# A change to a kernel

A Trainium2 kernel in raw Bass. Each change is traced through the code before it is run; then its result is given, and at the end why.

## The inputs

From the reference program:

~~~python
D_MODEL = 1024
BATCH = 1
SEQ = 1024
DEPTH = 1
PLE_DIM = 256
N_HEADS = 16
N_KV_HEADS = 2
HEAD_DIM = 64
GROUP = N_HEADS // N_KV_HEADS
ATTN_WIDTH = N_HEADS * HEAD_DIM
KV_WIDTH = N_KV_HEADS * HEAD_DIM
CONV_WIDTH = D_MODEL
CONV_KERNEL = 31
WINDOW = 128
BLOCK = 128
ROPE_DIM = HEAD_DIM // 4
ROPE_THETA = 500000.0
N_BRANCH = 2
EPS = 1e-6
MAX_POS_OFFSET = 1024
COL_SIZES = (CONV_WIDTH, CONV_WIDTH, CONV_WIDTH,
             ATTN_WIDTH, KV_WIDTH, KV_WIDTH, ATTN_WIDTH,
             D_MODEL, D_MODEL)
IN_WIDTH = sum(COL_SIZES)
kernel_name = "hybrid_conformer_conv_swa_sink_gated_merge"
_drawn_inputs = setup_inputs
def setup_inputs(seed: int = 0) -> dict:
    key = jax.random.key(seed)
    ks = jax.random.split(key, 20)
    f32 = jnp.float32
    x = jax.random.normal(ks[0], (BATCH, SEQ, D_MODEL), f32)
    p = jax.random.normal(ks[1], (DEPTH, BATCH, SEQ, PLE_DIM), f32)
    offsets = jax.random.randint(ks[2], (BATCH, 1), 0, MAX_POS_OFFSET, dtype=jnp.int32)
    positions = offsets + jnp.arange(SEQ, dtype=jnp.int32)[None, :]
    w_in = jax.random.normal(ks[3], (DEPTH, D_MODEL, IN_WIDTH), f32) * D_MODEL ** -0.5
    ln_pre = 1.0 + 0.05 * jax.random.normal(ks[4], (DEPTH, D_MODEL), f32)
    ln_post = 1.0 + 0.05 * jax.random.normal(ks[5], (DEPTH, D_MODEL), f32)
    w_dw = jax.random.normal(ks[6], (DEPTH, CONV_KERNEL, CONV_WIDTH), f32) * CONV_KERNEL ** -0.5
    b_dw = 0.02 * jax.random.normal(ks[7], (DEPTH, CONV_WIDTH), f32)
    conv_ln_g = 1.0 + 0.05 * jax.random.normal(ks[8], (DEPTH, CONV_WIDTH), f32)
    conv_ln_b = 0.02 * jax.random.normal(ks[9], (DEPTH, CONV_WIDTH), f32)
    w_pw = jax.random.normal(ks[10], (DEPTH, CONV_WIDTH, CONV_WIDTH), f32) * CONV_WIDTH ** -0.5
    sinks = 0.5 * jax.random.normal(ks[11], (DEPTH, N_HEADS), f32)
    w_br_conv = jax.random.normal(ks[12], (DEPTH, CONV_WIDTH, D_MODEL), f32) * CONV_WIDTH ** -0.5
    w_br_attn = jax.random.normal(ks[13], (DEPTH, ATTN_WIDTH, D_MODEL), f32) * ATTN_WIDTH ** -0.5
    w_out = jax.random.normal(ks[14], (DEPTH, D_MODEL, D_MODEL), f32) * D_MODEL ** -0.5
    w_ple_gate = jax.random.normal(ks[15], (DEPTH, D_MODEL, D_MODEL), f32) * D_MODEL ** -0.5
    w_ple_proj = jax.random.normal(ks[16], (DEPTH, PLE_DIM, D_MODEL), f32) * PLE_DIM ** -0.5
    return {"x": x, "p": p, "positions": positions, "w_in": w_in, "ln_pre": ln_pre,
            "ln_post": ln_post, "w_dw": w_dw, "b_dw": b_dw, "conv_ln_g": conv_ln_g,
            "conv_ln_b": conv_ln_b, "w_pw": w_pw, "sinks": sinks, "w_br_conv": w_br_conv,
            "w_br_attn": w_br_attn, "w_out": w_out, "w_ple_gate": w_ple_gate,
            "w_ple_proj": w_ple_proj}
def setup_inputs(seed=0):
    import zlib
    import numpy as np
    out = dict(_drawn_inputs(seed))
    spreads = {}
    factors = {'conv_ln_b': 4.323, 'sinks': 8.0}
    for name, (base, spread) in spreads.items():
        noise = np.random.default_rng([zlib.crc32(name.encode()), seed]).standard_normal(out[name].shape)
        drawn = base * np.exp(spread * noise) if base else spread * noise
        out[name] = __import__('jax').numpy.asarray(drawn.astype(out[name].dtype))
    for name, factor in factors.items():
        out[name] = (out[name] * factor).astype(out[name].dtype)
    return out
~~~

## The kernel

This version passes the check below. Parts that the changes do not touch are left out, as marked.

~~~python
from contextlib import ExitStack
import concourse.bass as bass
from concourse import mybir
F32 = mybir.dt.float32
F32R = mybir.dt.float32r
I32 = mybir.dt.int32
U32 = mybir.dt.uint32
ALU = mybir.AluOpType
ACT = mybir.ActivationFunctionType
AX_X = mybir.AxisListType.X
P = 128
D = 1024
S = 1024
KT = D // P
HALF = 512
PLE_KT = 2
# ... lines 17 to 19 left out
NB = S // P
HD = 64
# ... lines 22 to 30 left out
D0 = 50
# ... lines 32 to 34 left out
H0 = 82
I0 = 98
TILES = 114
WTILES = 98
PLE_STEPS = 2
FIRST = PLE_KT * P
# ... lines 41 to 45 left out
def build(nc, dram):
    with ExitStack() as ctx:
        def sem(name):
            return ctx.enter_context(nc.semaphore(name))
        KB = 1024
        start = (nc.sbuf_base + 31) // 32 * 32
        RA, RB, RC, RD, RE = (start + 32 * KB * j for j in range(5))
        W = start + 160 * KB
        G = W + 24 * KB
        def at(name, shape, dt, offset):
            return nc.alloc_sbuf_tensor_at(name, [P] + shape, dt, offset=offset)
        h_hi = at("h_hi", [KT, S], F32R, RA)
        h_lo = at("h_lo", [KT, S], F32R, RB)
        ple_out = at("ple_out", [KT, S], F32, RB)
        conv = at("conv", [KT, S], F32, RC)
        qo = at("qo", [KT, S], F32, RD)
        p_raw = at("p_raw", [PLE_KT, S], F32, RD)
        p_hi = at("p_hi", [PLE_KT, S], F32R, RD + 8 * KB)
# ... lines 64 to 69 stand in the diff
        sin_t = at("sin_t", [S], F32, RE + 16 * KB)
        rtmp = at("rtmp", [S], F32, RE + 20 * KB)
        v_t = at("v_t", [S], F32, RE + 24 * KB)
        k_raw = at("k_raw", [S], F32, RE + 28 * KB)
        probs = [at(f"probs{g}", [HEADS // 2, P], F32, RE + KB * (24, 12)[g]) for g in range(2)]
        pt_all = at("pt_all", [2, HALF], F32, RE + 16 * KB)
        pt_prev = at("pt_prev", [2, HALF], F32, RE + 20 * KB)
        vstep = at("vstep", [NB - 1, P], F32, RE + 28 * KB)
        o_hi = at("o_hi", [KT, S], F32R, RE)
# ... lines 79 to 84 left out
        m_hi = at("m_hi", [KT, S], F32R, RB)
        m_lo = at("m_lo", [KT, S], F32R, RA)
        wout = at("wout", [KT, S], F32, RC)
        x1_hi = at("x1_hi", [KT, S], F32R, RE)
        x1_lo = at("x1_lo", [KT, S], F32R, RD)
        result = at("result", [KT, S], F32, RA)
        ple_all = at("ple_all", [KT, S], F32, RB)
        w_raw = at("w_raw", [2, KT * P], F32, W)
        w_hi = at("w_hi", [2, KT * P], F32R, W + 8 * KB)
        w_lo = at("w_lo", [2, KT * P], F32R, W + 16 * KB)
        tanh_t = at("tanh_t", [S], F32, G)
        diag = at("diag", [NB, P], F32, G)
        diag_ln = at("diag_ln", [NB, P], F32, G + 4 * KB)
        x_ring = at("x_ring", [4, HALF], F32, G + 4 * KB)
        ring = at("ring", [2, S], F32, G + 4 * KB)
        work = at("work", [S], F32, G + 12 * KB)
        square = at("square", [HALF], F32, G + 14 * KB)
        sums = at("sums", [S], F32, G + 16 * KB)
        ident = at("ident", [P], F32, G + 20 * KB)
        ones = at("ones", [P], F32, G + 20 * KB + 512)
# ... lines 105 to 116 left out
        psg = ctx.enter_context(nc.psum_tensor("psg", [P, 2, S], F32))
        psb = ctx.enter_context(nc.psum_tensor("psb", [P, 4, HALF], F32))
        consts_loaded = sem("consts_loaded")
        masks_loaded = sem("masks_loaded")
        w_first_loaded = sem("w_first_loaded")
        w_first_hi = sem("w_first_hi")
# ... lines 123 to 131 stand in the diff
        ps_free = [sem("ps_free0"), sem("ps_free1")]
        spilled = [sem("spilled0"), sem("spilled1")]
        ple_spilled = [sem(f"ple_spilled{k}") for k in range(KT)]
        gate_loaded = [sem("gate_loaded0"), sem("gate_loaded1")]
        tanh_ready = sem("tanh_ready")
# ... lines 137 to 141 left out
        p_hi_ready = sem("p_hi_ready")
        p_lo_ready = sem("p_lo_ready")
        ang_ready = sem("ang_ready")
        sin_ready = sem("sin_ready")
        sq_ready = sem("sq_ready")
        sq_used = sem("sq_used")
# ... lines 148 to 152 left out
        bcast_done = sem("bcast_done")
        full_ready = sem("full_ready")
# ... lines 155 to 186 left out
        XT, PT, WALL, COLS, CONST, POS, SINKS, OUT = (dram[n] for n in (
            "xT", "pT", "weights", "cols", "masks", "positions", "sinks_b", "outT"))
        GATES, PLE = dram["gates"], dram["ple"]
        banks01 = psb[:, 0:2, :].rearrange("p b s -> p (b s)")
# ... lines 191 to 195 left out
        def col(name, k):
            return cols[:, k + COL[name]:k + COL[name] + 1]
        class Chain:
# ... lines 199 to 204 left out
                self.eng.wait_ge(self.s, self.base + self.n)
            def enter(self, i, per, first=0):
                self.before, self.per = self.base + self.n, per
                self.base, self.n = (i - first) * per + self.before, 0
            def leave(self, times):
# ... lines 210 to 216 stand in the diff
            return (2 * m, 2 * m + 1) if m < KT // 2 else ()
        def norm_beside(m):
            return ((0,), (1, 2), (3,), (4, 5), (6,), (7,), (), ())[m]
        block = ctx.enter_context(nc.Block())
        @block.sync
        def _(sp):
            def load_weights(step, slot, need=None):
# ... lines 224 to 245 stand in the diff
                with sp.Fori(0, KT // 2) as i:
                    for j in range(2):
                        load_weights(i * 2 + (tiles + PLE_STEPS + j), j, i * 2 + (first + j + 1))
            def store(h, m):
                sp.wait_ge(out_ready[h], m + 1)
                sp.dma_start(OUT[:, m, h * HALF:(h + 1) * HALF],
                             result[:, m, h * HALF:(h + 1) * HALF]).then_inc(stored, 16)
# ... lines 253 to 256 left out
            sp.wait_ge(stored, 16 * 2 * KT)
        @block.tensor
        def _(pe):
            def product(slot, rhs_hi, rhs_lo, ready=None, kts=KT, wslot=0, wk=0, halves=(0, 1), beside=None):
                for k in range(kts):
                    if beside is not None:
                        beside(k)
                    if ready is not None:
                        pe.wait_ge(lo_ready, ready + k + 1)
                    passes = ((w_hi, rhs_hi), (w_lo, rhs_hi), (w_hi, rhs_lo))
                    for n, (w, r) in enumerate(passes):
                        for h in halves:
                            mm = nc.tensor.matmul(psg[:, slot, h * HALF:(h + 1) * HALF],
# ... lines 270 to 273 left out
            def first_pair():
                order = [(0, 0)] + [(slot, k - slot) for k in range(1, KT - 2) for slot in range(2)]
                order += [(0, KT - 2), (0, KT - 1)] + [(1, k) for k in range(KT - 3, KT)]
                for slot, k in order:
# ... lines 278 to 282 left out
                    for n, (w, r) in enumerate(((w_hi, h_hi), (w_lo, h_hi), (w_hi, h_lo))):
                        for h in range(2):
                            mm = nc.tensor.matmul(psg[:, slot, h * HALF:(h + 1) * HALF], w[:, slot, k * P:(k + 1) * P],
                                                  r[:, k, h * HALF:(h + 1) * HALF],
                                                  start=(k == 0 and n == 0), stop=(k == KT - 1 and n == 2))
                    if k == KT - 1:
                        mm.then_inc(tile_done, 1)
            def tile(a2, j, rhs_hi, rhs_lo, ready=None, halves=(0, 1), beside=None):
                pe.wait_ge(w_lo_ready, a2 * 2 + (j + PLE_STEPS + 1))
                pe.wait_ge(ps_free[j], a2 + 4)
                product(j, rhs_hi, rhs_lo, ready, wslot=j, halves=halves, beside=beside)
# ... lines 294 to 297 left out
            def late_pair(first, rhs_hi, rhs_lo, ready, half):
                cols_h = slice(half * HALF, (half + 1) * HALF)
                order = [(0, k) for k in range(KT - 1)] + [(1, 0), (1, 1), (1, 2), (0, KT - 1)]
                order += [(1, k) for k in range(3, KT)]
                for slot, k in order:
                    if k == 0:
                        pe.wait_ge(w_lo_ready, first + slot + PLE_STEPS + 1)
                        pe.wait_ge(ps_free[slot], first // 2 + 4)
                    if slot == 0:
                        pe.wait_ge(lo_ready, ready + k + 1)
                    for n, (w, r) in enumerate(((w_hi, rhs_hi), (w_lo, rhs_hi), (w_hi, rhs_lo))):
                        mm = nc.tensor.matmul(psg[:, slot, cols_h], w[:, slot, k * P:(k + 1) * P], r[:, k, cols_h],
# ... lines 310 to 323 stand in the diff
                pe.wait_ge(ready, count)
                for c in blocks:
# ... lines 326 to 356 stand in the diff
            ple_tile(1)
            ple_tile(2)
            pe.wait_ge(ps_free[0], 1)
            ple_tile(3)
# ... lines 361 to 372 stand in the diff
            def turn_values(k):
                if k != 1:
                    return
                pe.wait_ge(ps_free[1], 4 + V_TILE // 2 + 1)
                for c in range(NB):
                    mm = nc.tensor.transpose(psb[:, 2 + c // 4, (c % 4) * P:(c % 4 + 1) * P], v_t[:, c * P:(c + 1) * P], ident[:])
                mm.then_inc(v_turned, 1)
            tile(Q0 // 2, 0, h_hi, h_lo)
            tile(Q0 // 2, 1, h_hi, h_lo, beside=turn_values)
            pairs(Q0 + 2, C0, h_hi, h_lo)
            def scores(p, jp):
# ... lines 384 to 392 left out
                for j2 in range(2):
                    for par in range(2):
                        rows = slice(par * HD, par * HD + HD)
                        lo = P if n == 0 else 0
                        mm = nc.tensor.matmul(psb[:, 2 * jp + par, j2 * 2 * P + lo:(j2 + 1) * 2 * P],
# ... lines 398 to 400 left out
            def turn(p, jp):
# ... lines 402 to 408 left out
                for h in range(4):
                    mm = nc.tensor.transpose(turn_bank[:, h * P:(h + 1) * P], probs[g][:, 4 * jp + h, :], ident[:])
                mm.then_inc(turned, 1)
            def outputs(p, jp):
# ... lines 413 to 421 left out
                for par in range(2):
                    mm = nc.tensor.matmul(out_bank[par * HD:(par + 1) * HD, jp * 2 * P:(jp + 1) * 2 * P], vkeys[:, n, gs],
# ... lines 424 to 430 left out
            def attention(p):
                n, h = divmod(p, 2)
                t = C0 + n
                half = slice(h * HALF, (h + 1) * HALF)
# ... lines 435 to 447 left out
                for k in range(KT):
                    if k in (1, 4) and p > 0:
                        turn(p - 1, k // 4)
                    for m, (w, r) in enumerate(((w_hi, h_hi), (w_lo, h_hi), (w_hi, h_lo))):
                        mm = nc.tensor.matmul(psg[:, 0, half], w[:, t % 2, k * P:(k + 1) * P], r[:, k, half],
                                              start=(k == 0 and m == 0), stop=(k == KT - 1 and m == 2))
                mm.then_inc((half_done, tile_done)[h], 1)
# ... lines 455 to 462 left out
            def conv_mean(k):
# ... lines 464 to 466 left out
                for h in range(2):
                    mm = nc.tensor.matmul(psb[:, h, :], ones[:], sums[:, h * HALF:(h + 1) * HALF], start=True, stop=True)
                mm.then_inc(mean_done, 1)
            outputs(2 * NB - 2, 0)
            outputs(2 * NB - 2, 1)
            pe.wait_ge(half_free, NB)
            pe.wait_ge(ps_free[1], D0 // 2 + 4)
            tile(D0 // 2, 0, h_hi, h_lo, beside=attention_end)
            pe.wait_ge(o_ready, 2 * NB)
# ... lines 476 to 491 stand in the diff
        def _(pool):
            own = Chain(pool, pool_own)
            nc.gpsimd.memset(ones[:], 1.0).then_inc(init_done, 1)
            own.step(nc.gpsimd.memset(expo[:], -0.5))
            pool.wait_ge(init_done, 1)
            own.wait()
            own.step(nc.gpsimd.tensor_tensor(rstd[:], ones[:, 0:NB], expo[:], ALU.pow))
            def rsqrt(n, c=slice(0, NB)):
# ... lines 500 to 506 stand in the diff
            own.wait()
            nc.gpsimd.tensor_scalar(cos_t[:], cos_t[:], -2.0, 1.0, ALU.mult, ALU.add).then_inc(trig_ready, 1)
# ... lines 509 to 523 stand in the diff
                act.wait_ge(tile_done, a2 * 2 + (j + KT + 1))
            def read_out(a2, j):
                act.wait_ge(ps_free[j], a2 + 5)
            def split_high(dst, k, src, scale=1.0):
                settled()
# ... lines 529 to 590 stand in the diff
                product_done(a2, 0)
                act.wait_ge(ps_free[1], i * 2 + 3)
                nc.scalar.activation(tanh_t[:], psg[:, 0, :], ACT.Tanh, scale=0.5).then_inc(ps_free[0], 1)
                high(a2, 2)
                high(a2, 3)
                product_done(a2, 2)
                if not first:
                    act.wait_ge(spilled[0], i * 16)
                nc.scalar.activation(ring[:, 0, :], psg[:, 0, :], ACT.Tanh, scale=0.5).then_inc(ps_free[0], 1)
# ... lines 600 to 605 left out
                nc.scalar.activation(ring[:, 1, :], psg[:, 1, :], ACT.Tanh, scale=0.5).then_inc(ps_free[1], 1)
# ... lines 607 to 667 left out
            def gate_half(p):
                n, h = divmod(p, 2)
                half = slice(h * HALF, (h + 1) * HALF)
# ... lines 671 to 712 left out
            def square_conv(c):
# ... lines 714 to 716 left out
                nc.scalar.activation(ring[:, c % 2, :], conv[:, c, :], ACT.Square).then_inc(sq_made, 1)
            for m in range(KT):
                a2, j = (D0 + m) // 2, m % 2
                product_done(a2, j)
                act.wait_ge(full_ready, m + KT)
                nc.scalar.activation(tanh_t[:], psg[:, j, :], ACT.Tanh, scale=0.5).then_inc(tanh_ready, 1)
                high(a2, j + 2)
                act.wait_ge(full_ready, m + (KT + 1))
# ... lines 725 to 728 left out
            def load_gate(r, slot, a2):
                act.wait_ge(ps_free[slot], a2 + 4)
                act.dma_start(ring[:, slot, :], GATES[:, r, :]).then_inc(gate_loaded[slot], 16)
            def norm_tanh(k):
                act.wait_ge(ln_scaled, k + 1)
                if k >= 2:
                    act.wait_ge(ln_full, k - 1)
                nc.scalar.activation((tanh_t, work)[k % 2][:], conv[:, k, :], ACT.Tanh, bias=half_b[:, k:k + 1],
                                     scale=half_g[:, k:k + 1]).then_inc(ln_tanh, 1)
# ... lines 738 to 744 stand in the diff
                if m == 0:
                    act.wait_ge(tile_done, E0 + KT)
                for k in norm_beside(m):
                    norm_tanh(k)
# ... lines 749 to 753 left out
            with act.Fori(0, KT // 2) as i:
# ... lines 755 to 761 left out
            with act.Fori(0, KT // 2) as i:
                a2 = i + G0 // 2
                for j in range(2):
# ... lines 765 to 767 left out
                    act.wait_ge(full_ready, m + (2 * KT + 1))
# ... lines 769 to 773 left out
            def w_out_tile(a2, j, m, h):
                half = slice(h * HALF, (h + 1) * HALF)
# ... lines 776 to 781 left out
            def x1_high(h, k):
                half = slice(h * HALF, (h + 1) * HALF)
# ... lines 784 to 787 left out
            def gate_tile(a2, j, m, h, more=True):
                half = slice(h * HALF, (h + 1) * HALF)
# ... lines 790 to 800 left out
            for m in range(KT):
# ... lines 802 to 804 left out
                if m == 1:
                    for k in (0, KT // 2):
                        act.dma_start(ple_all[:, k:k + KT // 2, :], PLE[:, k:k + KT // 2, :]).then_inc(ple_loaded, 16)
# ... lines 808 to 813 left out
        def _(dve):
            own = Chain(dve, vec)
            stt = nc.vector.scalar_tensor_tensor
            def product_done(a2, j):
                dve.wait_ge(tile_done, a2 * 2 + (j + KT + 1))
            def low(step, slot):
                dve.wait_ge(w_hi_ready, step + 1)
                nc.vector.tensor_tensor(w_lo[:, slot, :], w_raw[:, slot, :], w_hi[:, slot, :].bitcast(F32),
                                        ALU.subtract).then_inc(w_lo_ready, 1)
            def tile_low(t):
                low(t + PLE_STEPS, t % 2)
            def split_low(dst, hi, k, src, count, scale=1.0):
                dve.wait_ge(hi_ready, count)
                stt(dst[:, k, :], src, scale, hi[:, k, :].bitcast(F32), ALU.mult, ALU.subtract).then_inc(lo_ready, 1)
# ... lines 828 to 877 stand in the diff
            own.step(nc.vector.tensor_scalar(cos_t[:], v_t[:], cols[:, COL_INV:COL_INV + 1], None, ALU.mult))
            own.wait()
            own.step(nc.vector.tensor_scalar(sin_t[:], cos_t[:], 0.15915494309189535, MAGIC, ALU.mult, ALU.add))
            own.wait()
            own.step(nc.vector.tensor_scalar(sin_t[:], sin_t[:], MAGIC, None, ALU.subtract))
            tile_low(2)
            for part in TWO_PI:
                own.wait()
                own.step(stt(cos_t[:], sin_t[:], -part, cos_t[:], ALU.mult, ALU.add))
            own.wait()
            nc.vector.tensor_scalar(cos_t[:], cos_t[:], 3.1415925, -3.1415925, ALU.min, ALU.max).then_inc(ang_ready, 1)
            dve.wait_ge(tile_done, KT)
            nc.vector.memset(u[0][:, 0:PAD], 0.0)
            nc.vector.memset(u[1][:, 0:PAD], 0.0).then_inc(conv_done, 1)
            def conv_input(i):
# ... lines 893 to 896 left out
                stt(u[i % 2][:, PAD:], tanh_t[:], 1.0, psg[:, 1, :], ALU.add, ALU.mult).then_inc(ps_free[1], 1)
            def add_to_mean(i):
                dve.wait_ge(conv_done, i + 2)
                dve.wait_ge(csum_done, i + 1)
                nc.vector.tensor_tensor(sums[:], sums[:], conv[:, i, :], ALU.add).then_inc(csum_done, 1)
            def conv_steps():
                for i in range(KT):
                    def tap(j):
                        return cols[:, COL_TAPS + i * TAPS + j:COL_TAPS + i * TAPS + j + 1]
                    acc, src = conv[:, i, :], u[i % 2]
# ... lines 907 to 999 left out
            def gate_half(p):
                n, h = divmod(p, 2)
                half = slice(h * HALF, (h + 1) * HALF)
# ... lines 1003 to 1013 left out
            nc.vector.tensor_tensor(vstep[:], vkeys[:, 0:NB - 1, :], vkeys[:, 1:NB, :], ALU.subtract).then_inc(vstep_ready, 1)
# ... lines 1015 to 1028 left out
            mask_turned(2 * NB - 1, 0)
            mask_turned(2 * NB - 1, 1)
            def centre(c):
                dve.wait_ge(mean_done, 1)
                stt(conv[:, c, :], banks01, -1.0 / D, conv[:, c, :], ALU.mult, ALU.add).then_inc(centred, 1)
            def add_to_variance(c):
                dve.wait_ge(sq_made, c + 1)
                dve.wait_ge(var_summed, c + 1)
                nc.vector.tensor_tensor(sums[:], sums[:], ring[:, c % 2, :], ALU.add).then_inc(var_summed, 1)
            own.wait()
# ... lines 1039 to 1046 stand in the diff
                dve.wait_ge(ps_free[j], a2 + 5)
                nc.vector.tensor_tensor(qo[:, m, :], qo[:, m, :], work[:], ALU.mult).then_inc(full_ready, 1)
                if m < KT // 2:
                    centre(2 * m)
                    centre(2 * m + 1)
                split_low(o_lo, o_hi, m, qo[:, m, :], m + (KT + 1), 0.5)
                if m < KT // 2:
# ... lines 1054 to 1060 stand in the diff
                own.step(nc.vector.tensor_scalar(conv[:, k, :], conv[:, k, :], col("ln_g", k), col("ln_b", k), ALU.mult, ALU.add))
                own.wait()
                stt(conv[:, k, :], (tanh_t, work)[k % 2][:], 1.0, conv[:, k, :], ALU.add, ALU.mult).then_inc(ln_full, 1)
            def c_low(k):
                split_low(c_lo, c_hi, k, conv[:, k, :], k + (2 * KT + 1), 0.5)
# ... lines 1066 to 1068 left out
            for m in range(KT):
# ... lines 1070 to 1080 left out
                stt(merged[:, m, :], ring[:, j, :], 1.0, psg[:, j, :], ALU.add, ALU.mult).then_inc(ps_free[j], 1)
                tile_low(E0 + m + 2)
            c_low(KT - 1)
            with dve.Fori(0, KT // 2) as i:
                for j in range(2):
# ... lines 1086 to 1088 left out
                    nc.vector.tensor_tensor(work[:], psg[:, j, :], ring[:, j, :], ALU.mult).then_inc(ps_free[j], 1)
                    low(i * 2 + (j + F0 + 2 + PLE_STEPS), j)
                    split_low(y_lo, y_hi, m, work[:], m + (3 * KT + 1), 0.5)
            with dve.Fori(0, KT // 2) as i:
                for j in range(2):
                    m = i * 2 + j
                    gate(i + G0 // 2, j, i + 9)
                    dve.wait_ge(full_ready, m + 2 * KT)
                    stt(work[:], ring[:, j, :], 1.0, psg[:, j, :], ALU.add, ALU.mult).then_inc(ps_free[j], 1)
                    dve.wait_ge(ps_free[j], i + (G0 // 2 + 5))
                    nc.vector.tensor_tensor(merged[:, m, :], merged[:, m, :], work[:], ALU.add).then_inc(full_ready, 1)
                    low(i * 2 + (j + G0 + 2 + PLE_STEPS), j)
                    split_low(m_lo, m_hi, m, merged[:, m, :], m + (4 * KT + 1), 0.5)
            own.step(nc.vector.memset(sums[:], 0.0))
            own.wait()
            def add_square(a2, j, m, h):
                half = slice(h * HALF, (h + 1) * HALF)
                dve.wait_ge(ps_free[j], a2 + 5)
                dve.wait_ge(sq_used, m + (h + 1) * KT)
# ... lines 1108 to 1114 stand in the diff
                nc.vector.tensor_tensor(wout[:, k, half], wout[:, k, half], x_ring[:, k % 4, :], ALU.add).then_inc(full_ready, 1)
            def x1_low(h, k):
                half = slice(h * HALF, (h + 1) * HALF)
                dve.wait_ge(hi_ready, (5 + h) * KT + k + 1)
                nc.vector.tensor_tensor(x1_lo[:, k, half], wout[:, k, half], x1_hi[:, k, half].bitcast(F32),
                                        ALU.subtract).then_inc(lo_ready, 1)
# ... lines 1121 to 1125 left out
            def gate_tiles(h, ms):
                half = slice(h * HALF, (h + 1) * HALF)
                for m in ms:
                    dve.wait_ge(ps_free[m % 2], (I0 + h * KT + m) // 2 + 5)
                    own.step(stt(result[:, m, half], result[:, m, half], 1.0, ple_all[:, m, half], ALU.add, ALU.mult))
                own.wait()
                for m in ms:
                    stt(result[:, m, half], result[:, m, half], 0.5, wout[:, m, half], ALU.mult, ALU.add).then_inc(out_ready[h], 1)
            with dve.Fori(0, KT // 2) as i:
                for j in range(2):
                    add_square(i + H0 // 2, j, i * 2 + j, 0)
# ... lines 1137 to 1151 stand in the diff
            for m in range(KT):
                if m < KT - 2:
                    tile_low(I0 + KT + m + 2)
                if early_gates(m):
                    gate_tiles(0, early_gates(m))
                gate_tiles(1, (m,))
SHAPES = {"xT": [P, KT, S], "pT": [P, PLE_KT, S], "weights": [P, PLE_STEPS + WTILES, KT * P], "cols": [P, NCOL],
          "masks": [P, 3, P], "positions": [P, S], "sinks_b": [P, HEADS]}
def kernel(x, p, positions, w_in, ln_pre, ln_post, w_dw, b_dw, conv_ln_g, conv_ln_b,
# ... lines 1161 to 1169 left out
    first = np.stack([glu, val, gconv, gattn], axis=2).reshape(P, 4 * KT, KT * P)
# ... lines 1171 to 1180 left out
    part, free = np.arange(P)[:, None], np.arange(P)[None, :]
# ... lines 1182 to 1192 left out
    dram = {n: nc.dram_tensor(n, SHAPES[n], mybir.dt.from_np(a.dtype), kind="ExternalInput").ap() for n, a in arrays.items()}
    dram["gates"] = nc.dram_tensor("gates", [P, 3 * KT, S], F32, kind="Internal").ap()
    dram["ple"] = nc.dram_tensor("ple", [P, KT, S], F32, kind="Internal").ap()
    dram["outT"] = nc.dram_tensor("outT", [P, KT, S], F32, kind="ExternalOutput").ap()
# ... lines 1197 to 1200 left out
~~~

## The check

Each version is built for the chip and then run in the instruction-level simulator with its race detector on. The run must end, and the outputs must be finite and agree with the reference within bounds. A version can fail by a data race, a semaphore race, a deadlock, NaN or inf, wrong values, a read of memory that it has not written, or a refusal by the build. The simulator fills memory that was never written with NaN and refuses most reads of bytes that still belong to an earlier tile. The race detector takes semaphore waits and drains, with what follows from them, as order. Queue order serves between TensorE's matmuls and transposes, except in the row-tile case below; on another engine it does not order a compute instruction's write after an earlier compute instruction's read, whatever the distance. It also counts as data races, when nothing orders them, two engines on one PSUM bank and 32-partition quadrant, reads included; two matmuls from different row tiles of one tiling mode into one bank and quadrant; and two Pool instructions in which different Q7 cores both read or both write the same 16 partitions, the cores being counted from each operand's start partition. A wait on an engine's compute instruction covers its earlier compute instructions. Most reads of SBUF or PSUM bytes last written under another tensor's name are refused, padding included.

## Change 1, to the kernel above

~~~diff
--- before.py
+++ after.py
@@ -64,6 +64,9 @@
         p_lo = at("p_lo", [PLE_KT, S], F32R, RD + 16 * KB)
         u_size = (4 * (PAD + S) + 31) // 32 * 32
         u = [at(f"u{j}", [PAD + S], F32, RD + 32 * KB - u_size * (2 - j)) for j in range(2)]
+        wp_raw = at("wp_raw", [PLE_STEPS, KT * P], F32, RE)
+        wp_hi = at("wp_hi", [PLE_STEPS, KT * P], F32R, RE + 8 * KB)
+        wp_lo = at("wp_lo", [PLE_STEPS, KT * P], F32R, RE + 16 * KB)
         kdup = at("kdup", [2, S], F32, RE)
         vkeys = at("vkeys", [NB, P], F32, RE + 8 * KB)
         cos_t = at("cos_t", [S], F32, RE + 12 * KB)
@@ -123,9 +126,10 @@
         w_first_lo = sem("w_first_lo")
         ple_free = sem("ple_free")
         pos_loaded = sem("pos_loaded")
-        p_loaded = [sem("p_loaded0"), sem("p_loaded1")]
+        p_loaded = [sem(f"p_loaded{n}") for n in range(3)]
         x_loaded = [sem(f"x_loaded{k}") for k in range(KT)]
         w_loaded = [sem("w_loaded0"), sem("w_loaded1")]
+        wp_loaded = [sem("wp_loaded0"), sem("wp_loaded1")]
         w_hi_ready = sem("w_hi_ready")
         w_lo_ready = sem("w_lo_ready")
         tile_done = sem("tile_done")
@@ -210,7 +214,11 @@
                 assert self.n == self.per, (self.n, self.per)
                 self.base, self.n = self.before + self.per * times, 0
         def ple_slot(t):
-            return (0, 1, None, 0, 1, None, 0, 1)[t]
+            return (0, 1, None, 0, 1, None, 0, None)[t]
+        def ple_freed(t):
+            slot = ple_slot(t)
+            return ple_free if slot is None else ps_free[slot]
+        P_PARTS = ((0, slice(0, HALF)), (0, slice(HALF, S)), (1, slice(0, S)))
         def x1_beside(m):
             return ((), (0, 1), (2,), (3,), (4,), (5,), (6,), (7,))[m]
         def early_gates(m):
@@ -224,22 +232,31 @@
                 if need is not None:
                     sp.wait_ge(w_lo_ready, need)
                 sp.dma_start(w_raw[:, slot, :], WALL[:, step, :]).then_inc(w_loaded[slot], 16)
-            sp.dma_start(w_raw[:, 0, 0:FIRST], WALL[:, 0, 0:FIRST]).then_inc(w_first_loaded, 16)
-            for k in range(PLE_KT):
-                sp.dma_start(p_raw[:, k, :], PT[:, k, :]).then_inc(p_loaded[k], 16)
-            sp.dma_start(w_raw[:, 0, FIRST:], WALL[:, 0, FIRST:]).then_inc(w_loaded[0], 16)
+            sp.dma_start(wp_raw[:, 0, 0:FIRST], WALL[:, 0, 0:FIRST]).then_inc(w_first_loaded, 16)
+            sp.dma_start(wp_raw[:, 0, FIRST:], WALL[:, 0, FIRST:]).then_inc(wp_loaded[0], 16)
             for k in range(4):
                 sp.dma_start(conv[:, k, :], XT[:, k, :]).then_inc(x_loaded[k], 16)
-            load_weights(1, 1)
+            sp.dma_start(wp_raw[:, 1, :], WALL[:, 1, :]).then_inc(wp_loaded[1], 16)
             for k in range(4, KT):
                 sp.dma_start(conv[:, k, :], XT[:, k, :]).then_inc(x_loaded[k], 16)
             sp.dma_start(ident[:], CONST[:, 0, :]).then_inc(consts_loaded, 16)
             sp.dma_start(cols[:], COLS).then_inc(consts_loaded, 16)
+            load_weights(PLE_STEPS, 0)
+            load_weights(PLE_STEPS + 1, 1)
             sp.dma_start(upper[:], CONST[:, 1, :]).then_inc(masks_loaded, 16)
             sp.dma_start(upper_q[:], CONST[:, 2, :]).then_inc(masks_loaded, 16)
             sp.dma_start(sinks[:], SINKS).then_inc(masks_loaded, 16)
             sp.dma_start(k_raw[:].bitcast(I32), POS).then_inc(pos_loaded, 16)
-            with sp.Fori(0, H0 // 2) as i:
+            def spill_ple(t):
+                sp.wait_ge(ple_freed(t), (1, 1, 1, 2, 4, 2, 4, 3)[t])
+                sp.dma_start(PLE[:, t, :], ple_out[:, t, :]).then_inc(ple_spilled[t], 16)
+            for t in range(6):
+                spill_ple(t)
+            load_weights(PLE_STEPS + 2, 0, PLE_STEPS + 1)
+            load_weights(PLE_STEPS + 3, 1, PLE_STEPS + 2)
+            spill_ple(6)
+            spill_ple(7)
+            with sp.Fori(2, H0 // 2) as i:
                 for j in range(2):
                     load_weights(i * 2 + (PLE_STEPS + j), j, i * 2 + (j + 1))
             for first, tiles in ((H0, H0), (H0 + KT, H0), (I0, H0 + KT), (I0 + KT, H0 + KT)):
@@ -310,14 +327,14 @@
                                               start=(k == 0 and n == 0), stop=(k == KT - 1 and n == 2))
                     if k == KT - 1:
                         mm.then_inc(tile_done, 1)
-            def norm_pair(first, rhs_hi, rhs_lo, ready, half, n):
-                blocks = (range(NB // 2), range(NB // 2, NB))[n - 3]
+            def norm_pair(first, rhs_hi, rhs_lo, ready, half, h):
+                blocks = (range(NB // 2), range(NB // 2, NB))[h]
                 def sum_squares(k):
                     if k == 4:
-                        mean_square(sq_used, (n - 1) * KT, blocks)
+                        mean_square(sq_used, (h + 2) * KT, blocks)
                 def roots(k):
                     if k == 1:
-                        broadcast(n, (n - 3,))
+                        broadcast(h + 4, (h,))
                 tile(first // 2, 0, rhs_hi, rhs_lo, ready, (half,), sum_squares)
                 tile(first // 2, 1, rhs_hi, rhs_lo, None, (half,), roots)
             def mean_square(ready, count, blocks=range(NB), bank=2):
@@ -326,31 +343,34 @@
                     mm = nc.tensor.matmul(psb[:, bank, c:c + 1], sums[:, c * P:(c + 1) * P], ones[:, 0:1],
                                           start=True, stop=True)
                 mm.then_inc(msq_done, 1)
-            def broadcast(n, banks=(0, 1), source=diag):
+            def broadcast(n, banks=(0, 1), source=diag, first=0):
                 pe.wait_ge(diag_ready, n)
                 dg = source[:].rearrange("p c q -> p (c q)")
-                for h, bank in enumerate(banks):
+                for h, bank in enumerate(banks, first):
                     mm = nc.tensor.matmul(psb[:, bank, :], ones[:], dg[:, h * HALF:(h + 1) * HALF], start=True, stop=True)
                 mm.then_inc(bcast_done, 1)
+            def ple_step(t, k):
+                slot = ple_slot(t)
+                cols_k = slice(((t % 4) * PLE_KT + k) * P, ((t % 4) * PLE_KT + k + 1) * P)
+                for n, (w, r) in enumerate(((wp_hi, p_hi), (wp_lo, p_hi), (wp_hi, p_lo))):
+                    if t == 0 and n == 1 and k == 0:
+                        pe.wait_ge(w_first_lo, 1)
+                    for h in range(2):
+                        if t == 0 and n == 0:
+                            pe.wait_ge(p_hi_ready, 3 if k == 1 else h + 1)
+                        if t == 0 and n == 2:
+                            pe.wait_ge(p_lo_ready, 3 if k == 1 else h + 1)
+                        out = psb[:, 2 + h, :] if slot is None else psg[:, slot, h * HALF:(h + 1) * HALF]
+                        mm = nc.tensor.matmul(out, w[:, t // 4, cols_k], r[:, k, h * HALF:(h + 1) * HALF],
+                                              start=(k == 0 and n == 0), stop=(k == PLE_KT - 1 and n == 2))
+                if k == PLE_KT - 1:
+                    mm.then_inc(tile_done, 1)
             def ple_tile(t):
-                slot = ple_slot(t)
                 for k in range(PLE_KT):
-                    if t == 6 and k == 1:
-                        broadcast(1)
-                    cols_k = slice(((t % 4) * PLE_KT + k) * P, ((t % 4) * PLE_KT + k + 1) * P)
-                    for n, (w, r) in enumerate(((w_hi, p_hi), (w_lo, p_hi), (w_hi, p_lo))):
-                        if t == 0 and n == 0:
-                            pe.wait_ge(p_hi_ready, k + 1)
-                        if t == 0 and n == 1 and k == 0:
-                            pe.wait_ge(w_first_lo, 1)
-                        if t == 0 and n == 2:
-                            pe.wait_ge(p_lo_ready, k + 1)
-                        for h in range(2):
-                            out = psb[:, 2 + h, :] if slot is None else psg[:, slot, h * HALF:(h + 1) * HALF]
-                            mm = nc.tensor.matmul(out, w[:, t // 4, cols_k], r[:, k, h * HALF:(h + 1) * HALF],
-                                                  start=(k == 0 and n == 0), stop=(k == PLE_KT - 1 and n == 2))
-                mm.then_inc(tile_done, 1)
+                    ple_step(t, k)
             pe.wait_ge(init_done, 1)
+            for n in range(8):
+                nc.tensor.matmul(psb[:, 0, 0:P], ones[:], ones[:], start=True, stop=True)
             pe.wait_ge(w_first_hi, 1)
             ple_tile(0)
             pe.wait_ge(w_lo_ready, 1)
@@ -361,12 +381,16 @@
             pe.wait_ge(w_lo_ready, 2)
             pe.wait_ge(ps_free[1], 1)
             ple_tile(4)
-            mean_square(sq_used, KT, bank=0)
             pe.wait_ge(ple_free, 1)
             ple_tile(5)
+            mean_square(sq_used, KT, range(NB // 2), 0)
+            mean_square(sq_used, KT, range(NB // 2, NB), 1)
             pe.wait_ge(ps_free[0], 2)
-            ple_tile(6)
-            pe.wait_ge(ps_free[1], 2)
+            ple_step(6, 0)
+            broadcast(1, (0,))
+            ple_step(6, 1)
+            broadcast(2, (1,), first=1)
+            pe.wait_ge(ple_free, 2)
             ple_tile(7)
             first_pair()
             pairs(A0 + 2, Q0, h_hi, h_lo)
@@ -476,16 +500,16 @@
             tile(D0 // 2, 1, h_hi, h_lo, beside=conv_mean)
             pairs(D0 + 2, D0 + 6, h_hi, h_lo)
             tile(D0 // 2 + 3, 0, h_hi, h_lo, beside=lambda k: mean_square(var_summed, KT + 1) if k == 1 else None)
-            tile(D0 // 2 + 3, 1, h_hi, h_lo, beside=lambda k: broadcast(2, source=diag_ln) if k == 1 else None)
+            tile(D0 // 2 + 3, 1, h_hi, h_lo, beside=lambda k: broadcast(3, source=diag_ln) if k == 1 else None)
             pairs(E0, F0, o_hi, o_lo, KT)
             pairs(F0, G0, c_hi, c_lo, 2 * KT)
             pairs(G0, H0, y_hi, y_lo, 3 * KT)
             late_pair(H0, m_hi, m_lo, 4 * KT, 0)
             pairs(H0 + 2, H0 + KT, m_hi, m_lo, None, (0,))
             H1, I1 = H0 + KT, I0 + KT
-            norm_pair(H1, m_hi, m_lo, None, 1, 3)
+            norm_pair(H1, m_hi, m_lo, None, 1, 0)
             pairs(H1 + 2, I0, m_hi, m_lo, None, (1,))
-            norm_pair(I0, x1_hi, x1_lo, 5 * KT, 0, 4)
+            norm_pair(I0, x1_hi, x1_lo, 5 * KT, 0, 1)
             pairs(I0 + 2, I1, x1_hi, x1_lo, None, (0,))
             pairs(I1, TILES, x1_hi, x1_lo, 6 * KT, (1,))
         @block.gpsimd
@@ -500,7 +524,8 @@
                 pool.wait_ge(msq_ready, n)
                 own.wait()
                 nc.gpsimd.tensor_tensor(rstd[:, c], mean_sq[:, c], expo[:, c], ALU.pow).then_inc(rstd_ready, 1)
-            rsqrt(1)
+            rsqrt(1, slice(0, NB // 2))
+            rsqrt(2, slice(NB // 2, NB))
             nc.gpsimd.memset(sums[:], 0.0).then_inc(csum_done, 1)
             pool.wait_ge(sin_ready, 1)
             own.step(nc.gpsimd.tensor_tensor(cos_t[:], v_t[:], v_t[:], ALU.mult))
@@ -509,15 +534,15 @@
             nc.gpsimd.tensor_scalar(sin_t[:], sin_t[:], cols[:, COL_SGN:COL_SGN + 1], None, ALU.mult).then_inc(trig_ready, 1)
             pool.wait_ge(mean_done, 1)
             nc.gpsimd.memset(sums[:], 0.0).then_inc(var_summed, 1)
-            rsqrt(2)
-            rsqrt(3, slice(0, NB // 2))
-            rsqrt(4, slice(NB // 2, NB))
+            rsqrt(3)
+            rsqrt(4, slice(0, NB // 2))
+            rsqrt(5, slice(NB // 2, NB))
         @block.scalar
         def _(act):
             def settled():
                 act.nop(nofuse=True)
             def high(a2, j):
-                act.wait_ge(w_loaded[j % 2], (a2 + j // 2) * 16 + 32)
+                act.wait_ge(w_loaded[j % 2], (a2 + j // 2) * 16 + 16)
                 act.wait_ge(tile_done, a2 * 2 + (j + KT - 1))
                 nc.scalar.activation(w_hi[:, j % 2, :], w_raw[:, j % 2, :], ACT.Copy).then_inc(w_hi_ready, 1)
             def product_done(a2, j):
@@ -529,62 +554,58 @@
                 nc.scalar.activation(dst[:, k, :], src, ACT.Copy, scale=scale).then_inc(hi_ready, 1)
             def spill(dst, slot):
                 act.dma_start(dst, ring[:, slot, :]).then_inc(spilled[slot], 16)
+            for n, (k, part) in enumerate(P_PARTS):
+                act.dma_start(p_raw[:, k, part], PT[:, k, part]).then_inc(p_loaded[n], 16)
             act.wait_ge(w_first_loaded, 16)
-            nc.scalar.activation(w_hi[:, 0, 0:FIRST], w_raw[:, 0, 0:FIRST], ACT.Copy).then_inc(w_first_hi, 1)
-            for k in range(PLE_KT):
-                act.wait_ge(p_loaded[k], 16)
-                nc.scalar.activation(p_hi[:, k, :], p_raw[:, k, :], ACT.Copy).then_inc(p_hi_ready, 1)
-            act.wait_ge(w_loaded[0], 16)
-            nc.scalar.activation(w_hi[:, 0, FIRST:], w_raw[:, 0, FIRST:], ACT.Copy).then_inc(w_hi_ready, 1)
+            nc.scalar.activation(wp_hi[:, 0, 0:FIRST], wp_raw[:, 0, 0:FIRST], ACT.Copy).then_inc(w_first_hi, 1)
+            for n, (k, part) in enumerate(P_PARTS):
+                act.wait_ge(p_loaded[n], 16)
+                nc.scalar.activation(p_hi[:, k, part], p_raw[:, k, part], ACT.Copy).then_inc(p_hi_ready, 1)
+            act.wait_ge(wp_loaded[0], 16)
+            nc.scalar.activation(wp_hi[:, 0, FIRST:], wp_raw[:, 0, FIRST:], ACT.Copy).then_inc(w_hi_ready, 1)
             squares = (tanh_t, work)
             def read_ple(t):
                 slot = ple_slot(t)
                 src = psb[:, 2:4, :].rearrange("p b s -> p (b s)") if slot is None else psg[:, slot, :]
-                freed = ple_free if slot is None else ps_free[slot]
                 act.wait_ge(tile_done, t + 1)
-                nc.scalar.activation(ple_out[:, t, :], src, ACT.Copy).then_inc(freed, 2 if t >= KT - 2 else 1)
-            def spill_ple(t):
-                slot = ple_slot(t)
-                freed = ple_free if slot is None else ps_free[slot]
-                act.wait_ge(freed, (1, 1, 1, 2, 2, 2, 4, 4)[t])
-                act.dma_start(PLE[:, t, :], ple_out[:, t, :]).then_inc(ple_spilled[t], 16)
+                nc.scalar.activation(ple_out[:, t, :], src, ACT.Copy).then_inc(ple_freed(t), (1, 1, 1, 1, 3, 1, 2, 1)[t])
             def square_x(k):
                 act.wait_ge(x_loaded[k], 16)
-                if k >= 2:
+                if k == 0:
+                    nc.scalar.activation(sums[:], conv[:, k, :], ACT.Square).then_inc(sq_used, 1)
+                    return
+                if k >= 3:
                     act.wait_ge(sq_used, k - 1)
                 nc.scalar.activation(squares[k % 2][:], conv[:, k, :], ACT.Square).then_inc(sq_ready, 1)
-            def first_high(j, done):
-                act.wait_ge(w_loaded[j], 32)
-                act.wait_ge(tile_done, done)
+            def first_high(j):
+                act.wait_ge(w_loaded[j], 16)
                 nc.scalar.activation(w_hi[:, j, :], w_raw[:, j, :], ACT.Copy).then_inc(w_hi_ready, 1)
             def h_high(k):
                 act.wait_ge(full_ready, k + 1)
                 split_high(h_hi, k, conv[:, k, :])
-            for k in range(5):
-                square_x(k)
-                if k == 3:
-                    read_ple(0)
+            square_x(0)
+            square_x(1)
+            read_ple(0)
+            square_x(2)
+            square_x(3)
+            act.wait_ge(wp_loaded[1], 16)
+            nc.scalar.activation(wp_hi[:, 1, :], wp_raw[:, 1, :], ACT.Copy).then_inc(w_hi_ready, 1)
+            square_x(4)
+            read_ple(2)
             square_x(5)
-            read_ple(1)
             square_x(6)
             square_x(7)
-            read_ple(2)
-            first_high(0, 4)
             read_ple(3)
-            for t in range(4):
-                spill_ple(t)
-            for t in (4, 5):
-                read_ple(t)
-                spill_ple(t)
+            first_high(0)
+            read_ple(4)
+            first_high(1)
+            read_ple(5)
             h_high(0)
-            h_high(1)
             read_ple(6)
-            spill_ple(6)
-            h_high(2)
-            first_high(1, KT)
+            for k in range(1, 4):
+                h_high(k)
             read_ple(7)
-            spill_ple(7)
-            for k in range(3, KT):
+            for k in range(4, KT):
                 h_high(k)
             def glu_and_merge(i, first=False):
                 a2 = i * 2
@@ -738,7 +759,7 @@
             def c_high(k):
                 act.wait_ge(ln_full, k + 1)
                 split_high(c_hi, k, conv[:, k, :], 0.5)
-            act.wait_ge(bcast_done, 2)
+            act.wait_ge(bcast_done, 3)
             for m in range(KT):
                 a2, j = (E0 + m) // 2, m % 2
                 load_gate(m, j, a2)
@@ -828,50 +849,52 @@
             def variance(n, c=slice(0, NB), bank=2):
                 dve.wait_ge(msq_done, n)
                 nc.vector.tensor_scalar(mean_sq[:, c], psb[:, bank, c], 1.0 / D, EPS, ALU.mult, ALU.add).then_inc(msq_ready, 1)
-            def diagonal(n, c=slice(0, NB), into=diag):
+            def diagonal(n, c=slice(0, NB), into=diag, at=0):
                 k = c.stop - c.start
                 dve.wait_ge(rstd_ready, n)
-                nc.vector.tensor_tensor(into[:, 0:k, :], ident[:].rearrange("p (a q) -> p a q", a=1).to_broadcast([P, k, P]),
+                nc.vector.tensor_tensor(into[:, at:at + k, :], ident[:].rearrange("p (a q) -> p a q", a=1).to_broadcast([P, k, P]),
                                         rstd[:, c].rearrange("p (c a) -> p c a", a=1).to_broadcast([P, k, P]),
                                         ALU.mult).then_inc(diag_ready, 1)
             dve.wait_ge(w_first_hi, 1)
-            nc.vector.tensor_tensor(w_lo[:, 0, 0:FIRST], w_raw[:, 0, 0:FIRST], w_hi[:, 0, 0:FIRST].bitcast(F32),
+            nc.vector.tensor_tensor(wp_lo[:, 0, 0:FIRST], wp_raw[:, 0, 0:FIRST], wp_hi[:, 0, 0:FIRST].bitcast(F32),
                                     ALU.subtract).then_inc(w_first_lo, 1)
-            for k in range(PLE_KT):
-                dve.wait_ge(p_hi_ready, k + 1)
-                nc.vector.tensor_tensor(p_lo[:, k, :], p_raw[:, k, :], p_hi[:, k, :].bitcast(F32), ALU.subtract).then_inc(p_lo_ready, 1)
+            for n, (k, part) in enumerate(P_PARTS):
+                dve.wait_ge(p_hi_ready, n + 1)
+                nc.vector.tensor_tensor(p_lo[:, k, part], p_raw[:, k, part], p_hi[:, k, part].bitcast(F32),
+                                        ALU.subtract).then_inc(p_lo_ready, 1)
             dve.wait_ge(w_hi_ready, 1)
-            nc.vector.tensor_tensor(w_lo[:, 0, FIRST:], w_raw[:, 0, FIRST:], w_hi[:, 0, FIRST:].bitcast(F32),
+            nc.vector.tensor_tensor(wp_lo[:, 0, FIRST:], wp_raw[:, 0, FIRST:], wp_hi[:, 0, FIRST:].bitcast(F32),
                                     ALU.subtract).then_inc(w_lo_ready, 1)
-            for k in range(KT):
-                dve.wait_ge(sq_ready, k + 1)
-                sq = (tanh_t, work)[k % 2]
-                if k == 0:
-                    nc.vector.tensor_copy(sums[:], sq[:]).then_inc(sq_used, 1)
-                else:
-                    dve.wait_ge(sq_used, k)
-                    nc.vector.tensor_tensor(sums[:], sums[:], sq[:], ALU.add).then_inc(sq_used, 1)
+            dve.wait_ge(tile_done, 2)
+            nc.vector.tensor_copy(ple_out[:, 1, :], psg[:, 1, :]).then_inc(ps_free[1], 1)
+            for k in range(1, KT):
+                dve.wait_ge(sq_ready, k)
+                dve.wait_ge(sq_used, k)
+                nc.vector.tensor_tensor(sums[:], sums[:], (tanh_t, work)[k % 2][:], ALU.add).then_inc(sq_used, 1)
                 if k == 3:
-                    dve.wait_ge(w_loaded[1], 16)
-                    nc.vector.tensor_copy(w_hi[:, 1, :], w_raw[:, 1, :]).then_inc(w_hi_ready, 1)
-                    low(1, 1)
+                    dve.wait_ge(w_hi_ready, 2)
+                    nc.vector.tensor_tensor(wp_lo[:, 1, :], wp_raw[:, 1, :], wp_hi[:, 1, :].bitcast(F32),
+                                            ALU.subtract).then_inc(w_lo_ready, 1)
+            first, second = slice(0, NB // 2), slice(NB // 2, NB)
             dve.wait_ge(consts_loaded, 16 * 2)
+            variance(1, first, 0)
+            variance(2, second, 1)
+            diagonal(1, first)
+            diagonal(2, second, at=NB // 2)
+            tile_low(0)
+            tile_low(1)
+            dve.wait_ge(bcast_done, 2)
+            for k in range(KT + 1):
+                if k < KT:
+                    stt(conv[:, k, :], conv[:, k, :], col("ln_pre", k), banks01, ALU.mult, ALU.mult).then_inc(full_ready, 1)
+                if k > 0:
+                    dve.wait_ge(ple_spilled[k - 1], 16)
+                    split_low(h_lo, h_hi, k - 1, conv[:, k - 1, :], k)
             taps = cols[:, COL_TAPS:COL_TAPS + KT * TAPS]
             own.step(nc.vector.tensor_scalar(taps, taps, 0.5, None, ALU.mult))
             own.step(nc.vector.tensor_scalar(half_g[:], cols[:, COL["ln_g"]:COL["ln_g"] + KT], 0.5, None, ALU.mult))
             own.step(nc.vector.tensor_scalar(half_b[:], cols[:, COL["ln_b"]:COL["ln_b"] + KT], 0.5, None, ALU.mult))
-            variance(1, bank=0)
-            tile_low(0)
-            diagonal(1)
-            dve.wait_ge(bcast_done, 1)
-            for k in range(KT + 1):
-                if k < KT:
-                    stt(conv[:, k, :], conv[:, k, :], col("ln_pre", k), banks01, ALU.mult, ALU.mult).then_inc(full_ready, 1)
-                if k == 3:
-                    tile_low(1)
-                if k > 0:
-                    dve.wait_ge(ple_spilled[k - 1], 16)
-                    split_low(h_lo, h_hi, k - 1, conv[:, k - 1, :], k)
+            dve.wait_ge(tile_done, KT)
             dve.wait_ge(pos_loaded, 16)
             own.step(nc.vector.tensor_copy(v_t[:], k_raw[:].bitcast(I32)))
             own.wait()
@@ -1039,8 +1062,8 @@
             for m in range(KT):
                 a2, j = (D0 + m) // 2, m % 2
                 if m == 6:
-                    variance(2)
-                    diagonal(2, into=diag_ln)
+                    variance(3)
+                    diagonal(3, into=diag_ln)
                 dve.wait_ge(tanh_ready, m + (2 * KT + 1))
                 stt(work[:], tanh_t[:], 1.0, psg[:, j, :], ALU.add, ALU.mult).then_inc(ps_free[j], 1)
                 tile_low(D0 + m + 2)
@@ -1054,7 +1077,7 @@
                     add_to_variance(2 * m)
                     add_to_variance(2 * m + 1)
             def norm_scale(k):
-                dve.wait_ge(bcast_done, 2)
+                dve.wait_ge(bcast_done, 3)
                 nc.vector.tensor_tensor(conv[:, k, :], conv[:, k, :], banks01, ALU.mult).then_inc(ln_scaled, 1)
             def norm_finish(k):
                 dve.wait_ge(ln_tanh, k + 1)
@@ -1108,7 +1131,7 @@
                 nc.vector.tensor_tensor(sums[:, half], sums[:, half], square[:], ALU.add).then_inc(sq_used, 1)
             def x1_full(h, k):
                 half = slice(h * HALF, (h + 1) * HALF)
-                dve.wait_ge(bcast_done, 3 + h)
+                dve.wait_ge(bcast_done, 4 + h)
                 own.step(stt(wout[:, k, half], wout[:, k, half], col("ln_post", k), psb[:, h, :], ALU.mult, ALU.mult))
                 own.wait()
                 dve.wait_ge(x_again[k % 4], 16 * (2 * h + k // 4 + 1))
@@ -1137,15 +1160,15 @@
                     low(i * 2 + (j + H0 + 2 + PLE_STEPS), j)
             for m in range(KT):
                 if m == 0:
-                    variance(3, slice(0, NB // 2))
-                    diagonal(3, slice(0, NB // 2))
+                    variance(4, slice(0, NB // 2))
+                    diagonal(4, slice(0, NB // 2))
                 some_x1(0, m)
                 add_square((H0 + KT + m) // 2, m % 2, m, 1)
                 tile_low(H0 + KT + m + 2)
             for m in range(KT):
                 if m == 0:
-                    variance(4, slice(NB // 2, NB))
-                    diagonal(4, slice(NB // 2, NB))
+                    variance(5, slice(NB // 2, NB))
+                    diagonal(5, slice(NB // 2, NB))
                 some_x1(1, m)
                 tile_low(I0 + m + 2)
             dve.wait_ge(ple_loaded, 32)
~~~

### Trace

1. The hunks in order.
- Buffers: `wp_raw`, `wp_hi`, `wp_lo` at RE, RE+8K, RE+16K, 8 KiB each.
- Semaphores: three `p_loaded`, two `wp_loaded`.
- `ple_slot` puts tile 7 in psb banks 2-3; `ple_freed` and `P_PARTS` are new.
- SP: PLE weights load into `wp_raw`, steps 2 to 5 load outside the loop, SP issues the spills, and the loop starts at 2.
- PE: `norm_pair` is renumbered, `broadcast` gains `first`, `ple_step` is split out, eight warm-up matmuls go to psb bank 0, and the mean square and broadcast run in halves.
- Pool: five `rsqrt` calls.
- ACT: `high` waits 16 less, it issues the p loads, and the order is new.
- DVE: it copies PLE tile 1, makes two variances and diagonals, moves the taps, and waits `tile_done` KT earlier.
- Later counts of `bcast_done`, `msq` and `diag` rise by one.

2. Does the overlay in RE collide? `cos_t` (RE+12K) covers `wp_hi` step 1, `sin_t` and `rtmp` cover `wp_lo`, `vkeys` covers `wp_hi` step 0, and `kdup` covers `wp_raw`. PE reads wp operands until PLE tile 7. DVE runs `dve.wait_ge(tile_done, KT)` (8) before its first `cos_t` write; tile 7 increments to 8. ACT's and DVE's reads of `wp_raw` lie before that too. `v_t` (RE+24K) and `k_raw` (RE+28K) lie outside wp, so the early POS load is safe. Every wp read uses the wp name: `wp_raw` by DMA, `wp_hi` by ACT, `wp_lo` by DVE.

3. p thirds. ACT issues three DMAs, each on its own semaphore. `p_hi_ready` counts 1, 2, 3 for k0 h0, k0 h1, k1. PE waits `3 if k == 1 else h + 1`, which matches; `p_lo_ready` matches likewise. The first 256 columns of step 0 are covered by `w_first_hi` and `w_first_lo`; tile 0 uses exactly 0:256. Tile 1 waits `w_lo_ready` 1, tile 4 waits 2.

4. Is any PSUM slot overwritten unread? Slots are 0,1,N,0,1,N,0,N and increments 1,1,1,1,3,1,2,1. So `ps_free[0]` goes 1, 2, 4; `ps_free[1]` goes 1 (DVE), 4; `ple_free` goes 1, 2, 3. PE waits `ps_free[0]` 1 before tile 3, `ps_free[1]` 1 before 4, `ple_free` 1 before 5, `ps_free[0]` 2 before 6, `ple_free` 2 before 7. Each is the read of the slot's preceding tile. Both `ps_free` totals reach 4, the base of `a2 + 4`. The DVE increment of `ps_free[1]` precedes ACT's, since tile 4 waited on it.

5. Spill waits (1,1,1,2,4,2,4,3) against those: t0 s0=1, t1 s1=1, t2 N=1, t3 s0=2, t4 s1=4, t5 N=2, t6 s0=4, t7 N=3. All are exact. `h_lo` shares RB with `ple_out`; each `split_low` first waits `ple_spilled[k - 1]`, 16, so the DMA has finished reading.

6. Weight counts. Old `w_loaded[0]` held step 0 as its first 16; now step 2 gives 16. `high(0, 2)` waits 1*16+16 = 32, met by step 4. `w_hi_ready` goes 1 and 2 for wp, 3 and 4 for `first_high`; `low(2,0)` and `low(3,1)` wait 3 and 4. Step 4 loads at `w_lo_ready` 3 and step 5 at 4, after their slots were read. At i=2 steps 6 and 7 need 5 and 6, the lows of steps 4 and 5. At i=40 steps 82 and 83 need 81 and 82, the lows of steps 80 and 81. `first_high` needs no PE wait, because `w_hi` now has no PLE reader.

7. Squares. `square_x(0)` writes `sums` and raises `sq_used` to 1. k=1 fills `work`, k=2 `tanh_t`; k=3 waits `sq_used` 2, the sum of k=1; k=7 waits 6. DVE at k waits `sq_ready` k and `sq_used` k, ending at `sq_used` 8. `sq_ready` ends at 7, not 8; the printed later waits use `sq_used` and `ps_free`, not `sq_ready`.

8. Does the halved norm race? Two `mean_square` calls write bank 0 columns 0-3 and bank 1 columns 4-7. DVE reads bank 0 after `msq_done` 1 while PE may write bank 1: different banks. `broadcast(1, (0,))` waits `diag_ready` 1; DVE issued both variances before the first diagonal, and a wait on it covers them. The second uses `enumerate((1,), 1)`: h=1, `dg` 512:1024, written by `diagonal(2, second, at=NB // 2)`, 4:8. `diag` shares G with `tanh_t`; its last reader, DVE's k=6 sum, is behind `rstd_ready`, which follows `msq_done` and `sq_used` 8. Pool zeroes `sums` after `rsqrt(2)`, hence after both mean squares.

9. The broadcasts fall inside open tile 6. Its accumulation is in `psg` slot 0, while they are in psb, so the bank-wide `first_mm` clear that the Trainium skill gives on its PSUM page cannot touch it. The warm-ups write bank 0 from initialised `ones`, after `init_done`; `mean_square` follows on the same TensorE and starts fresh.

10. Can the new order lock? ACT does squares 0, 1, then read 0: tile 0 needs only p and step 0. DVE waits `tile_done` 2 before summing; tile 1 needs `w_lo_ready` 1, given earlier. ACT's wp step 1 follows square 3, which needs DVE's k=1; DVE's k=3 then waits `w_hi_ready` 2. Tiles 4 and 5 follow. `h_high(0)` needs `bcast_done` 2, which needs tile 6's matmuls but not its read. Read 6 follows; reads 6 and 7 come after only `full_ready` 1 and 4, while DVE's k=7 trip needs spill 6. SP's loads of steps 4 and 5 precede spill 6 and need DVE's two `tile_low`, placed before the bcast wait. No cycle appears.

11. Later counts. Variance, `rsqrt` and diagonal 3, 4, 5 agree with `broadcast(3)` and `broadcast(h + 4)`; `x1_full` waits 4+h; `(h + 2) * KT` is 16 and 24, as the old (n-1)*KT. The moved taps keep three `own.step`; the next `own.wait` covers them before conv. `first_pair`'s opening waits are left out; its printed totals (4 per slot, lo 3 and 4) match what they need.

12. PSUM sharing on reads: DVE's copy of tile 1 is in psg slot 1 beside ACT's slot 0; `banks01` reads lie beside tile 7 in banks 2-3. PLE in DRAM is reread by ACT long after DVE waited every `ple_spilled`. The DVE copy from PSUM is one fp32 input, legal.

13. No fault was found. The riskiest access is `h_lo` over `ple_out` with spills moved to SP, closed by `dve.wait_ge(ple_spilled[k - 1], 16)`; next is `cos_t` over `wp_hi`, closed by the `tile_done` wait. The remaining doubt is hidden users of changed counts. The forecast is a pass.

Verdict before the run: it passes the check (chance of passing: 85 in 100).

### Result

The version passed the check.

## Why change 1 passed

A near version failed with a semaphore race:

~~~text
SemaphoreRace: Activation (I-3110) waits for semaphore $118 w_loaded0 >= 16, which can be met by SP (I-119) (incremented it to 16) and also by SP (I-131) (incremented it to 32): on hardware the wait may pass after either.
~~~

From that version to this one:

~~~diff
--- before.py
+++ after.py
@@ -130,4 +130,5 @@
         x_loaded = [sem(f"x_loaded{k}") for k in range(KT)]
         w_loaded = [sem("w_loaded0"), sem("w_loaded1")]
+        wp_loaded = [sem("wp_loaded0"), sem("wp_loaded1")]
         w_hi_ready = sem("w_hi_ready")
         w_lo_ready = sem("w_lo_ready")
@@ -233,8 +234,8 @@
                 sp.dma_start(w_raw[:, slot, :], WALL[:, step, :]).then_inc(w_loaded[slot], 16)
             sp.dma_start(wp_raw[:, 0, 0:FIRST], WALL[:, 0, 0:FIRST]).then_inc(w_first_loaded, 16)
-            sp.dma_start(wp_raw[:, 0, FIRST:], WALL[:, 0, FIRST:]).then_inc(w_loaded[0], 16)
+            sp.dma_start(wp_raw[:, 0, FIRST:], WALL[:, 0, FIRST:]).then_inc(wp_loaded[0], 16)
             for k in range(4):
                 sp.dma_start(conv[:, k, :], XT[:, k, :]).then_inc(x_loaded[k], 16)
-            sp.dma_start(wp_raw[:, 1, :], WALL[:, 1, :]).then_inc(w_loaded[1], 16)
+            sp.dma_start(wp_raw[:, 1, :], WALL[:, 1, :]).then_inc(wp_loaded[1], 16)
             for k in range(4, KT):
                 sp.dma_start(conv[:, k, :], XT[:, k, :]).then_inc(x_loaded[k], 16)
@@ -542,5 +543,5 @@
                 act.nop(nofuse=True)
             def high(a2, j):
-                act.wait_ge(w_loaded[j % 2], (a2 + j // 2) * 16 + 32)
+                act.wait_ge(w_loaded[j % 2], (a2 + j // 2) * 16 + 16)
                 act.wait_ge(tile_done, a2 * 2 + (j + KT - 1))
                 nc.scalar.activation(w_hi[:, j % 2, :], w_raw[:, j % 2, :], ACT.Copy).then_inc(w_hi_ready, 1)
@@ -561,5 +562,5 @@
                 act.wait_ge(p_loaded[n], 16)
                 nc.scalar.activation(p_hi[:, k, part], p_raw[:, k, part], ACT.Copy).then_inc(p_hi_ready, 1)
-            act.wait_ge(w_loaded[0], 16)
+            act.wait_ge(wp_loaded[0], 16)
             nc.scalar.activation(wp_hi[:, 0, FIRST:], wp_raw[:, 0, FIRST:], ACT.Copy).then_inc(w_hi_ready, 1)
             squares = (tanh_t, work)
@@ -578,5 +579,5 @@
                 nc.scalar.activation(squares[k % 2][:], conv[:, k, :], ACT.Square).then_inc(sq_ready, 1)
             def first_high(j):
-                act.wait_ge(w_loaded[j], 32)
+                act.wait_ge(w_loaded[j], 16)
                 nc.scalar.activation(w_hi[:, j, :], w_raw[:, j, :], ACT.Copy).then_inc(w_hi_ready, 1)
             def h_high(k):
@@ -588,5 +589,5 @@
             square_x(2)
             square_x(3)
-            act.wait_ge(w_loaded[1], 16)
+            act.wait_ge(wp_loaded[1], 16)
             nc.scalar.activation(wp_hi[:, 1, :], wp_raw[:, 1, :], ACT.Copy).then_inc(w_hi_ready, 1)
             square_x(4)
~~~

The easiest place to break was the semaphore behind the weight loads. Change 1 gives the PLE weights their own buffer, `wp_raw`, and issues `load_weights(PLE_STEPS, 0)` with no `need`, so no earlier wait on SP holds it back until the step 0 load has been consumed.

In the near version that step 0 load, `sp.dma_start(wp_raw[:, 0, FIRST:], ...)`, still incremented `w_loaded[0]`, and so did the unguarded load of step 2. Two DMAs in flight could then both feed ACT's `act.wait_ge(w_loaded[0], 16)`; the message names both SP increments, to 16 and to 32. The rule comes from the message and from the Trainium skill's DMA page: one semaphore per in-flight slot where a consumer waits at an intermediate count, since engine completions of a later DMA can fill the count.

Here `.then_inc(wp_loaded[0], 16)` and `act.wait_ge(wp_loaded[0], 16)` keep the two apart, with `wp_loaded[1]` for step 1. The counts on `w_loaded` drop by 16 accordingly: `first_high` waits 16 and `high` waits `(a2 + j // 2) * 16 + 16`. The next load into each slot is held by `w_lo_ready` 3 and 4, after the slot's earlier load was waited for. Before the change, slot 0's next load was guarded by `load_weights(..., need)`: `w_lo_ready` 1 came only after step 0 was consumed.

On a chip. No chip run of this version is shown, and a pass in the simulator leaves that open.

The trace in hindsight. The forecast was right. Step 6 decided the counts: step 2 gives `w_loaded[0]` 16, step 4 gives 32, and the loads of steps 4 and 5 wait `w_lo_ready` 3 and 4. It recounted the values but did not ask whether two DMAs in flight could share a semaphore, so the near version's fault was passed by without being named; step 1 lists `wp_loaded` only as two new semaphores. Step 13 ranked `h_lo` over `ple_out` as riskiest instead.

Recounted, one step is false in part: step 9 puts both broadcasts inside open tile 6, but `broadcast(2, (1,), first=1)` comes after `ple_step(6, 1)`, which closes that tile, so only `broadcast(1, (0,))` falls inside it. Its conclusion stands, since both write `psb` and tile 6 is in `psg`. Step 11 rested on the left-out opening waits of `first_pair`, and step 13 left a doubt about hidden users of changed counts; the pass settles both for the simulator.

To carry over. When a change gives early loads their own buffer and thereby drops the wait between two DMAs, check that no two DMAs then in flight increment the same semaphore that a consumer waits on at an intermediate count.
